# A change to a kernel

A Trainium2 kernel in Tile. Each change is traced through the code before it is run; then its result is given, and at the end why.

## The inputs

From the reference program:

~~~python
D_MODEL = 1024
BATCH = 1
SEQ = 512
DEPTH = 1
HEAD_DIM = 64
N_ATT_HEADS = 12
ATT_WIDTH = N_ATT_HEADS * HEAD_DIM
DILATED_PATTERNS = ((128, 1), (512, 4), (2048, 16))
ATT_BLOCK = 128
SSM_EXPAND = 2
SSM_INNER = SSM_EXPAND * D_MODEL
SSM_HEAD_DIM = 64
SSM_HEADS = SSM_INNER // SSM_HEAD_DIM
SSM_GROUPS = 8
SSM_STATE = 128
SSM_CONV = 4
SSM_CHUNK = 128
CONV_DIM = SSM_INNER + 2 * SSM_GROUPS * SSM_STATE
FFN_HIDDEN = 4 * D_MODEL
N_BRANCHES = 2
IN_SPLITS = (ATT_WIDTH, ATT_WIDTH, ATT_WIDTH, SSM_INNER, CONV_DIM, SSM_HEADS, N_BRANCHES * D_MODEL)
IN_PROJ_WIDTH = sum(IN_SPLITS)
RMS_EPS = 1e-6
D_MIX = D_MODEL
D_CONV = D_MIX // 2
D_RET = D_MIX - D_CONV
N_RET_HEADS = 4
RET_HEAD_DIM = D_RET // N_RET_HEADS
CONV_WIDTH = 31
CHUNK = 128
D_FF = ((8 * D_MODEL // 3 + 255) // 256) * 256
D_PLE = 256
ROPE_BASE = 10000.0
EPS = 1e-6
D_IN = 2 * D_CONV + 4 * D_RET
_drawn_inputs = setup_inputs
def setup_inputs(seed=0):
    out = dict(first_inputs(seed))
    for name, value in second_inputs(seed + 1).items():
        if name != "x":
            out[name + "_2"] = value
    return out
def setup_inputs(seed=0):
    import zlib
    import numpy as np
    out = dict(_drawn_inputs(seed))
    spreads = {}
    factors = {'b_gate': 8.0,
     'mix_pre_norm_2': 6.559,
     'conv_dw_b_2': 22.25,
     'conv_ln_w_2': 46.185,
     'conv_ln_b_2': 46.036,
     'mix_post_norm_2': 33.197,
     'ffn_pre_norm_2': 41.984,
     'ffn_post_norm_2': 174.815,
     'ple_post_norm_2': 200.0}
    for name, (base, spread) in spreads.items():
        noise = np.random.default_rng([zlib.crc32(name.encode()), seed]).standard_normal(out[name].shape)
        drawn = base * np.exp(spread * noise) if base else spread * noise
        out[name] = __import__('jax').numpy.asarray(drawn.astype(out[name].dtype))
    for name, factor in factors.items():
        out[name] = (out[name] * factor).astype(out[name].dtype)
    return out
~~~

## The kernel

This version passes the check below. Parts that the changes do not touch are left out, as marked.

~~~python
from contextlib import ExitStack
from types import SimpleNamespace
import concourse.bass as bass
import concourse.tile as tile
from concourse import mybir
from concourse._compat import with_exitstack
F32 = mybir.dt.float32
F32R = mybir.dt.float32r
AF = mybir.ActivationFunctionType
ALU = mybir.AluOpType
PSUM = bass.MemoryType.PSUM
P = 128
S = 512
D = 1024
NT = S // P
KD = D // P
EPS = 1e-6
Q0, K0, V0, Z0 = 0, 768, 1536, 2304
XBC0, B0, C0, DT0, G0 = 4352, 6400, 7424, 8448, 8480
N_HEADS = 12
GROUPS = 8
RET_SCALE = 128.0 ** -0.5
CONV2 = 31
D_FF2 = 2816
def alibi():
    def pow2(m):
        start = 2.0 ** (-8.0 / m)
        return [start ** (i + 1) for i in range(m)]
    return pow2(8) + pow2(16)[0::2][:4]
# ... lines 30 to 47 left out
    half = 64
# ... lines 49 to 59 left out
RET_CD = [(1.0 - 2.0 ** (-5.0 - h)) ** 128 for h in range(4)]
# ... lines 61 to 69 left out
):
    nc = tc.nc
    act, dve, pool, pe, dma = nc.scalar, nc.vector, nc.gpsimd, nc.tensor, nc.sync
    const = ctx.enter_context(tc.tile_pool(name="const", bufs=1))
    wp = ctx.enter_context(tc.tile_pool(name="wp", bufs=1))
    wrp = ctx.enter_context(tc.tile_pool(name="wrp", bufs=2))
    wsp = ctx.enter_context(tc.tile_pool(name="wsp", bufs=6))
    nbp = ctx.enter_context(tc.tile_pool(name="nbp", bufs=2))
    smp = ctx.enter_context(tc.tile_pool(name="smp", bufs=4))
    psp = ctx.enter_context(tc.tile_pool(name="psp", bufs=8, space=PSUM))
    def ps_tile(name):
        return psp.tile([P, 512], F32, tag="ps", name=name)
    def dump(name, ap):
        if dbg is not None and name in dbg:
            nc.sync.dma_start(dbg[name], ap)
    N = SimpleNamespace(extra=None, slots=0, pools=0)
    state = SimpleNamespace(clock=0.0, inside=False)
    L_SSD = (4.0, 7.0, 8.0, 7.0)
    L_ATT = (3.0, 5.0, 1.5, 3.0)
    tasks = []
    def cost(us):
        state.clock += us
    def run_stage(t):
        state.inside = True
        try:
            lat = next(t.gen)
            t.ready = state.clock + lat if lat >= 0 else t.ready - lat
        except StopIteration:
            t.done = True
            tasks.remove(t)
        state.inside = False
    def poll():
        if state.inside:
            return
        for t in list(tasks):
            while not t.done and t.ready <= state.clock and (t.after is None or t.after.done):
                run_stage(t)
    def side(gen, delay=0.0, after=None):
        t = SimpleNamespace(gen=gen, ready=state.clock + delay, done=False, after=after)
        tasks.append(t)
        return t
    def require(*ts):
        for t in ts:
            while not t.done:
                live = [q for q in tasks if q.after is None or q.after.done]
                nxt = min(live, key=lambda q: q.ready)
                state.clock = max(state.clock, nxt.ready)
                run_stage(nxt)
    def free_size(ap):
        n = 1
        for d in ap.shape[1:]:
            n *= d
        return n
    def mm(o, lhsT, rhs, start, stop):
        n, m = free_size(o), free_size(lhsT)
        if lhsT.dtype == F32R:
            cost(max(n, 256) / 2400.0)
        else:
            cost(max(4 * n, 256) / 2400.0 * (0.55 if m <= 64 else 1.0))
        pe.matmul(o, lhsT=lhsT, rhs=rhs, start=start, stop=stop)
    def tr(o, i, idn):
        cost(0.109)
        pe.transpose(o, i, idn)
    c0_sb = const.tile([P, 3 * P + 32 + P + 16], F32, name="c0_sb")
    dma.dma_start(c0_sb[:, 0:P], c0[:, 0:P])
    ident = c0_sb[:, 0:P]
    triu = c0_sb[:, P:2 * P]
    ones = c0_sb[:, 2 * P:3 * P]
    sel = const.tile([64, 32], F32R, name="sel")
    ones_r = const.tile([P, P], F32R, name="ones_r")
# ... lines 140 to 142 left out
    neghalf = const.tile([P, 1], F32, name="neghalf")
    dve.memset(neghalf, -0.5)
    eps_c = const.tile([P, 1], F32, name="eps_c")
    dve.memset(eps_c, EPS)
    def bcast_rows(v, n):
        return bass.AP(v.tensor, v.offset, [[0, P], [1, n]])
    def norm_vec(v, name):
        t = nbp.tile([P, D], F32, tag="nb", name=name)
        dma.dma_start(t, bcast_rows(v, D))
        return t
    def slot(name):
        N.slots += 1
        if N.extra is not None and N.slots % 8 >= 6:
            return N.extra.tile([P, 2, 1024], F32R, tag="wx", name=name)
        return wsp.tile([P, 2, 1024], F32R, tag="ws", name=name)
    lo_eng = {"e": dve}
    def split_weights(dst_hi, dst_lo, src):
        act.copy(dst_hi, src)
        lo_eng["e"].tensor_sub(dst_lo, src, dst_hi)
    def lo_on_pool(load):
        def f():
            lo_eng["e"] = pool
            r = load()
            lo_eng["e"] = dve
            return r
        return f
    def load_fm(pieces, nk, name):
        raw = wrp.tile([P, 2048], F32, tag="wr", name=f"{name}r")
# ... lines 171 to 176 left out
        slots = []
# ... lines 178 to 183 left out
    def load_tm(pieces, nk, per, name):
        raw = wrp.tile([P, 2048], F32, tag="wr", name=f"{name}r")
        width = sum(n for _, n in pieces)
        rv = raw[:, :nk * width].rearrange("p (k c) -> p k c", k=nk)
        c = 0
        for src, n in pieces:
            dma.dma_start(rv[:, :, c:c + n], src.rearrange("(k p) c -> p k c", p=P))
            c += n
        res = []
        for k in range(0, nk, per):
            m = min(per, nk - k)
            s = slot(f"{name}s{k}")
            v = s[:, :, :m * width].rearrange("p h (k c) -> p h k c", k=m)
            split_weights(v[:, 0], v[:, 1], rv[:, k:k + m, :])
            for j in range(m):
                res.append((v[:, 0, j, :], v[:, 1, j, :]))
        return res
    def fm_mm(ps, w, xf, ks, first=True, last=True, n0=0, n1=S):
        n = len(ks)
        for i, (kw, kx) in enumerate(ks):
            hi, lo = xf(kx, 0)[:, n0:n1], xf(kx, 1)[:, n0:n1]
            mm(ps[:, n0:n1], lhsT=w[:, 0, kw, :], rhs=hi, start=first and i == 0, stop=False)
            mm(ps[:, n0:n1], lhsT=w[:, 0, kw, :], rhs=lo, start=False, stop=False)
            mm(ps[:, n0:n1], lhsT=w[:, 1, kw, :], rhs=hi, start=False, stop=last and i == n - 1)
            poll()
    def tm_mm(ps, ws, xf, t, kx0=0, first=True, last=True):
        n = len(ws)
        for i, (hi, lo) in enumerate(ws):
            xh = xf(kx0 + i, 0)[:, t * P:(t + 1) * P]
            xl = xf(kx0 + i, 1)[:, t * P:(t + 1) * P]
            mm(ps, lhsT=xh, rhs=hi, start=first and i == 0, stop=False)
            mm(ps, lhsT=xh, rhs=lo, start=False, stop=False)
            mm(ps, lhsT=xl, rhs=hi, start=False, stop=last and i == n - 1)
            poll()
    def split_fm(dst, src):
        act.copy(dst[:, 0], src)
        dve.tensor_sub(dst[:, 1], src, dst[:, 0])
    units = []
    def unit(load, compute):
        units.append((load, compute))
    def step(fn):
        units.append((None, lambda _: fn()))
    AHEAD = 2
# ... lines 227 to 242 left out
    def rstd_of(parts, name):
        v = smp.tile([P, 1], F32, tag="ms", name=f"{name}v")
        if len(parts) == 2:
            dve.tensor_scalar(v, parts[0], parts[1], EPS, op0=ALU.add, op1=ALU.add)
        else:
            dve.tensor_scalar(v, parts[0], 1.0, EPS, op0=ALU.mult, op1=ALU.add)
        r = smp.tile([P, 1], F32, tag="rstd", name=f"{name}r")
        pool.tensor_tensor(r, v, neghalf, op=ALU.pow)
        return r
    def square_sum(src, junk, name):
        ss = smp.tile([P, 1], F32, tag="ss", name=f"{name}ss", bufs=8)
        act.activation(junk, src, AF.Square, scale=1.0 / 32.0, accum_out=ss)
        return ss
    def to_fm(src, u, t, name):
        for hf in range(2):
            ps = ps_tile(f"{name}{hf}")
            pv = ps.rearrange("p (k c) -> p k c", k=4)
            for k in range(4):
                tr(pv[:, k, :], src[:, (hf * 4 + k) * P:(hf * 4 + k + 1) * P], ident)
            sl = slice(hf * 4, hf * 4 + 4)
            act.copy(u[:, 0, sl, t * P:(t + 1) * P], pv)
            dve.tensor_sub(u[:, 1, sl, t * P:(t + 1) * P], pv, u[:, 0, sl, t * P:(t + 1) * P])
    def u_acc(u):
        return lambda k, hl: u[:, hl, k, :]
    up = ctx.enter_context(tc.tile_pool(name="up", bufs=1))
    spill = ctx.enter_context(tc.tile_pool(name="spill", bufs=1, space=bass.MemoryType.DRAM))
    wi = w_in[0]
    KK8 = [(k, k) for k in range(8)]
    held = {}
    def next_u(name):
        return up.tile([P, 2, KD, S], F32R, tag="U", name=name)
    def pools(stack, *specs):
        for name, bufs, *rest in specs:
            kw = {"side": rest[0]} if rest else {}
            N.pools += 1
            setattr(N, name, stack.enter_context(tc.tile_pool(name=f"{name}_{N.pools}", bufs=bufs, **kw)))
    def ld(w, c, n, r0=0, nk=8, name=""):
        return lambda: load_fm([(w[r0:r0 + nk * P, c:c + n], n)], nk, name)
    def ld2(a, b, name):
        return lambda: load_fm([a, b], 8, name)
    x_v = x[0].rearrange("(t p) d -> t p d", p=P)
    U = next_u("U1")
    XU = u_acc(U)
    u_ready = {}
    def norm_into(src, tmp, wb, u, t, name):
        ss = square_sum(src, tmp, name)
        r = rstd_of([ss], name)
        dve.scalar_tensor_tensor(tmp, src, r[:, 0:1], wb, op0=ALU.mult, op1=ALU.mult)
        yield 3.0
        to_fm(tmp, u, t, name)
    convT = const.tile([P, P], F32, name="convT")
    vecT = const.tile([P, 76], F32, name="vecT")
    dwT = const.tile([P, 124], F32, name="dwT")
    dskip = const.tile([P, 16], F32, name="dskip")
    dtb = const.tile([P, 32], F32, name="dtb")
    ea = const.tile([P, 32], F32, name="ea")
    vlds = ExitStack()
    vld = vlds.enter_context(tc.tile_pool(name="vld", bufs=1, side="right"))
    sv = SimpleNamespace()
    def load_vectors():
        dma.dma_start(c0_sb[:, P:], c0[:, P:])
        r0 = vld.tile([P, P], F32, name="r0")
        dma.dma_start(r0, conv_w[0].rearrange("t (b p) -> (t b) p", p=P))
        r1 = vld.tile([76, P], F32, name="r1")
# ... lines 307 to 311 left out
        r2 = vld.tile([124, P], F32, name="r2")
        dma.dma_start(r2, conv_dw_w_2[0].rearrange("t (b p) -> (t b) p", p=P))
        dcol = vld.tile([32, 1], F32, name="dcol")
# ... lines 315 to 317 left out
        sv.r0, sv.r1, sv.r2, sv.dcol = r0, r1, r2, dcol
    def small_vectors():
        r0, r1, r2, dcol = sv.r0, sv.r1, sv.r2, sv.dcol
# ... lines 321 to 325 left out
        dm = vld.tile([32, 16], F32, name="dm")
# ... lines 327 to 336 left out
    x0p = x0s.enter_context(tc.tile_pool(name="x0", bufs=4, side="right"))
    wb0 = nbp.tile([P, D], F32, tag="nb", name="wb_mix")
    xts = [x0p.tile([P, D], F32, tag="xt", name=f"x0_{t}") for t in range(NT)]
    dma.dma_start(xts[0], x_v[0])
    dma.dma_start(wb0, bcast_rows(norm_mix_pre_w, D))
    def first_norm(t):
        xn = x0p.tile([P, D], F32, tag="xn", name=f"xn_{t}", bufs=2)
        u_ready["U1", t] = side(norm_into(xts[t], xn, wb0, U, t, f"n0_{t}"))
    ph1 = ExitStack()
    dtp = ph1.enter_context(tc.tile_pool(name="dtp", bufs=1))
    acs = dtp.tile([P, NT, 32], F32, name="acs")
    dt_sb = dtp.tile([P, NT, 32], F32, name="dt_sb")
    wd = dtp.tile([P, NT, 32], F32, name="wd")
    etot = dtp.tile([P, NT, 32], F32, name="etot")
    A2 = dtp.tile([64, S], F32R, name="A2")
    att_dram = [spill.tile([P, S], F32, name=f"attd{m}") for m in range(KD)]
    gs_dram = [spill.tile([P, S], F32, name=f"gsd{m}") for m in range(KD)]
    att = ExitStack()
    ap_ = att.enter_context(tc.tile_pool(name="ap", bufs=1))
    qkp = att.enter_context(tc.tile_pool(name="qkp", bufs=2))
    scp = att.enter_context(tc.tile_pool(name="scp", bufs=2))
    c1_sb = ap_.tile([P, 2 * 896], F32, name="c1_sb")
    vT = ap_.tile([P, NT, 768], F32, name="vT")
    dtraw = ap_.tile([P, NT, 32], F32, name="dtraw")
    def dt_math():
        n = [P, NT, 32]
        def tmp(name):
            return ap_.tile(n, F32, name=name)
# ... lines 365 to 376 left out
        la = ap_.tile([P, NT, 2, 32], F32, name="la")
# ... lines 378 to 381 left out
        ps = ps_tile("dtps")
        pv = ps[:, 0:128].rearrange("p (c h) -> p c h", c=NT)
        pt = ps[:, 128:256].rearrange("p (c h) -> p c h", c=NT)
# ... lines 385 to 394 left out
        ah = ap_.tile([64, S], F32R, name="ah")
# ... lines 396 to 411 left out
    def v_compute1(ws):
        for t in range(NT):
            ps = ps_tile(f"v1_{t}")
            tm_mm(ps[:, 0:288], ws, XU, t)
            act.copy(vT[:, t, 512:768], ps[:, 0:256])
            dve.tensor_copy(dtraw[:, t, :], ps[:, 256:288])
        held["dt"] = side(dt_math())
    def load_v0():
        r = load_tm([(wi[0:512, V0:V0 + 512], 512)], 4, 2, "wv0")
        dma.dma_start(xts[1], x_v[1])
        r += load_tm([(wi[512:1024, V0:V0 + 512], 512)], 4, 2, "wv1")
        dma.dma_start(xts[2], x_v[2])
        dma.dma_start(xts[3], x_v[3])
        load_vectors()
        dma.dma_start(c1_sb, c1)
        return r
    def load_v1():
        r = []
        for j, (k0, nk) in enumerate(((0, 3), (3, 3), (6, 2))):
            rows = wi[k0 * P:(k0 + nk) * P]
            r += load_tm([(rows[:, V0 + 512:V0 + 768], 256), (rows[:, DT0:DT0 + 32], 32)], nk, nk, f"wv2{j}")
        return r
    unit(load_v0, v_compute0)
    unit(load_v1, v_compute1)
    AO = []
    slopes = alibi()
    OFF = [0, 128, 384, 768]
    def attention(qs, kk, kl, pr):
        ps_of = {}
        scs = []
        for e in range(2):
            h = 2 * pr + e
            G = scp.tile([P, 896], F32, tag="G", name=f"G{h}", bufs=1)
            dve.scalar_tensor_tensor(G, c1_sb[:, 0:896], -slopes[h], c1_sb[:, 896:1792], op0=ALU.mult, op1=ALU.add)
            sc = scp.tile([P, 1280], F32, tag=f"sc{e}", name=f"sc{h}", bufs=1)
            scs.append(sc)
            mx = smp.tile([P, NT], F32, tag="mx", name=f"mx{h}")
            ls = smp.tile([P, NT], F32, tag="ls", name=f"ls{h}")
# ... lines 450 to 473 left out
        for e in range(2):
# ... lines 475 to 478 left out
            PT = scp.tile([P, 1280], F32, tag=f"PT{e}", name=f"PT{h}", bufs=1)
# ... lines 480 to 495 left out
        ao = N.aop.tile([P, 2, S], F32R, tag="ao", name=f"ao{pr}")
        split_fm(ao, po)
        AO.append(ao)
    def qk_compute(pr):
        def f(ws):
            qs = [qkp.tile([P, S], F32R, tag=f"qs{e}", name=f"qs{pr}_{e}") for e in range(2)]
            kk = [qkp.tile([P, S], F32R, tag=f"kk{e}", name=f"kk{pr}_{e}") for e in range(2)]
            kl = qkp.tile([P, S], F32R, tag="kl", name=f"kl{pr}")
# ... lines 504 to 517 left out
    for pr in range(6):
        unit(ld2((wi[:, Q0 + pr * P:Q0 + (pr + 1) * P], P), (wi[:, K0 + pr * P:K0 + (pr + 1) * P], P), f"wqk{pr}"),
             qk_compute(pr))
    gt = {}
    def gate_compute(kind, i):
        def f(ws):
            for m in range(2):
# ... lines 525 to 527 left out
                if kind == 0:
                    t = N.gap.tile([P, S], F32, name=f"gt{blk}")
                else:
                    t = N.gp.tile([P, S], F32, tag="cv", name=f"gt{blk}")
# ... lines 532 to 534 left out
                else:
                    dma.dma_start(gs_dram[2 * i + m], t)
        return f
    def att_proj(i):
        def f(ws):
            require(*[held["att", pr] for pr in range(6)])
            for m in range(2):
                ps = ps_tile(f"ap{i}_{m}")
                fm_mm(ps, ws[m], lambda k, hl: AO[k][:, hl, :], [(k, k) for k in range(6)])
                t = gt[2 * i + m]
                dve.tensor_mul(t, ps, t)
                dma.dma_start(att_dram[2 * i + m], t)
        return f
    for i in range(4):
        unit(ld(wi, G0 + 256 * i, 256, name=f"wga{i}"), gate_compute(0, i))
    for i in range(4):
        unit(ld(w_att_proj[0], 256 * i, 256, nk=6, name=f"wap{i}"), att_proj(i))
    ssd = ExitStack()
    grp = ExitStack()
    def open_ssd():
        require(held["dt"])
        att.close()
        pools(ssd, ("yp", 8), ("accp", 1))
        N.ssm_acc = N.accp.tile([P, KD, S], F32, name="ssm_acc")
        pools(grp, ("gp", 2), ("g1", 1))
    step(open_ssd)
    Y = {}
    def conv_block(ps, blk, dst, name):
        acc = N.gp.tile([P, S], F32, tag="cv", name=f"cv{name}")
        act.activation(acc, ps, AF.Identity, scale=convT[:, 96 + blk:97 + blk], bias=conv_bT[:, blk:blk + 1])
        for j in range(1, 4):
            dve.scalar_tensor_tensor(acc[:, j:], ps[:, :S - j], convT[:, (3 - j) * 32 + blk:(3 - j) * 32 + blk + 1],
                                     acc[:, j:], op0=ALU.mult, op1=ALU.add)
        act.activation(dst, acc, AF.Silu)
    def ssd_group(g, xF, Bf, Cf, zs):
        gp, g1 = N.gp, N.g1
        hs = slice(4 * g, 4 * g + 4)
        xd = g1.tile([P, NT, 256], F32, tag="xd", name=f"xd{g}")
        xdd = g1.tile([P, 3, 256], F32, tag="xdd", name=f"xdd{g}")
        for cc in range(2):
            ps = ps_tile(f"xT{g}_{cc}")
            pv = ps.rearrange("p (c f) -> p c f", c=2)
            for c in range(2):
                for b in range(2):
                    tr(pv[:, c, b * P:(b + 1) * P], xF[:, b, (2 * cc + c) * P:(2 * cc + c + 1) * P], ident)
            p4 = ps.rearrange("p (c h q) -> p c h q", c=2, h=4)
            n = [P, 2, 4, 64]
            dve.tensor_tensor(xd[:, 2 * cc:2 * cc + 2].rearrange("p c (h q) -> p c h q", h=4), p4,
                              dt_sb[:, 2 * cc:2 * cc + 2, hs].unsqueeze(3).to_broadcast(n), op=ALU.mult)
            m = 2 - cc
            dve.tensor_tensor(xdd[:, 2 * cc:2 * cc + m].rearrange("p c (h q) -> p c h q", h=4), p4[:, 0:m],
                              wd[:, 2 * cc:2 * cc + m, hs].unsqueeze(3).to_broadcast([P, m, 4, 64]), op=ALU.mult)
        pb = ps_tile(f"bT{g}")
        for c in range(3):
            tr(pb[:, c * P:(c + 1) * P], Bf[:, c * P:(c + 1) * P], ident)
        BT = g1.tile([P, 384], F32, tag="BT", name=f"BT{g}")
        act.copy(BT, pb[:, 0:384])
        pc = ps_tile(f"cb{g}")
        for c in range(NT):
            sl = slice(c * P, (c + 1) * P)
            mm(pc[:, sl], lhsT=Bf[:, sl], rhs=Cf[:, sl], start=True, stop=True)
        cbm = g1.tile([P, NT, P], F32, tag="cbm", name=f"cbm{g}")
        dve.tensor_tensor(cbm, pc.rearrange("p (c l) -> p c l", c=NT), triu.unsqueeze(1).to_broadcast([P, NT, P]),
                          op=ALU.mult)
        def decays(b):
            Ms, Cs = [], []
            for e in range(2):
# ... lines 602 to 604 left out
                dec = gp.tile([P, NT, P], F32, tag="dec", name=f"dec{h}")
# ... lines 606 to 608 left out
                M = gp.tile([P, NT, P], F32, tag=f"M{e}", name=f"M{h}", bufs=1)
                dve.tensor_mul(M, dec, cbm)
                Cp = gp.tile([P, 384], F32, tag=f"Cp{e}", name=f"Cp{h}", bufs=1)
                act.activation(Cp, pr_[:, P:S], AF.Exp)
                pool.tensor_mul(Cp, Cp, Cf[:, P:S])
                Ms.append(M)
                Cs.append(Cp)
            return Ms, Cs
        nxt = decays(0)
        yield L_SSD[0]
        sa = ps_tile(f"sa{g}")
        sb = ps_tile(f"sb{g}")
# ... lines 621 to 623 left out
        pv = g1.tile([P, 3, 4, 64], F32, tag="pv", name=f"pv{g}")
        n = [P, 4, 64]
        act.copy(pv[:, 0], st[0].rearrange("p (h q) -> p h q", h=4))
        for c in (1, 2):
            dve.tensor_tensor(pv[:, c], pv[:, c - 1], etot[:, c, hs].unsqueeze(2).to_broadcast(n), op=ALU.mult)
            dve.tensor_add(pv[:, c], pv[:, c], st[c].rearrange("p (h q) -> p h q", h=4))
        yield L_SSD[1]
        ys = []
        for b in range(2):
# ... lines 633 to 647 left out
            yb = gp.tile([P, S], F32, tag="yb", name=f"yb{blk}")
            dve.scalar_tensor_tensor(yb, xF[:, b, :], dskip[:, blk:blk + 1], py, op0=ALU.mult, op1=ALU.add)
            dve.tensor_mul(yb, yb, zs[:, b, :])
            ys.append(yb)
            yield L_SSD[2] if b == 0 else 0.0
        sq = [gp.tile([P, S], F32, tag=f"sq{b}", name=f"sq{g}_{b}", bufs=1) for b in range(2)]
        for b in range(2):
            act.activation(sq[b], ys[b], AF.Square)
        pool.tensor_add(sq[0], sq[0], sq[1])
        yt = [N.yp.tile([P, 2, S], F32R, tag="y", name=f"y{2 * g + b}") for b in range(2)]
        sr = yt[1]
        split_fm(sr, sq[0])
        yield L_SSD[3]
        pn = ps_tile(f"gn{g}")
        mm(pn, lhsT=ones_r, rhs=sr[:, 0], start=True, stop=False)
# ... lines 663 to 666 left out
        for b in range(2):
            blk = 2 * g + b
            dve.scalar_tensor_tensor(ys[b], ys[b], ssm_wT[:, blk:blk + 1], rst, op0=ALU.mult, op1=ALU.mult)
            split_fm(yt[b], ys[b])
            Y[blk] = yt[b]
    def x_compute(g):
        def f(ws):
            xF = N.gp.tile([P, 2, S], F32, tag="xF", name=f"xF{g}")
            for b in range(2):
                ps = ps_tile(f"px{g}_{b}")
                fm_mm(ps, ws[b], XU, KK8)
                conv_block(ps, 2 * g + b, xF[:, b, :], f"x{g}{b}")
            held["x"] = xF
        return f
    def bc_compute(g):
        def f(ws):
            for j, nm in enumerate("BC"):
                t = N.gp.tile([P, S], F32, tag=nm, name=f"{nm}{g}")
                ps = ps_tile(f"p{nm}{g}")
                fm_mm(ps, ws[j], XU, KK8)
                conv_block(ps, 16 + 8 * j + g, t, f"{nm}{g}")
                held[nm] = t
        return f
    def z_compute(g):
        def f(ws):
            zs = N.gp.tile([P, 2, S], F32, tag="zs", name=f"zs{g}")
            for b in range(2):
                ps = ps_tile(f"pz{g}_{b}")
                fm_mm(ps, ws[b], XU, KK8)
                act.activation(zs[:, b, :], ps, AF.Silu)
            held["ssd", g] = side(ssd_group(g, held["x"], held["B"], held["C"], zs), 0.0, held.get(("ssd", g - 1)))
        return f
    def half_proj(i):
        def f(ws):
            require(*[held["ssd", g] for g in range(4)])
            for m in range(2):
                ps = ps_tile(f"sp{i}_{m}")
                fm_mm(ps, ws[m], lambda k, hl: Y[k][:, hl, :], KK8)
                act.copy(N.ssm_acc[:, 2 * i + m, :], ps)
        return f
    def gs_unit(i):
        unit(ld(wi, G0 + 1024 + 256 * i, 256, name=f"wgs{i}"), gate_compute(1, i))
    for g in range(GROUPS):
        unit(ld(wi, XBC0 + 256 * g, 256, name=f"wx{g}"), x_compute(g))
        unit(ld2((wi[:, B0 + g * P:B0 + (g + 1) * P], P), (wi[:, C0 + g * P:C0 + (g + 1) * P], P), f"wbc{g}"),
             bc_compute(g))
        if g == 4:
            gs_unit(0)
            for i in range(4):
                unit(ld(w_ssm_proj[0], 256 * i, 256, name=f"wsa{i}"), half_proj(i))
        unit(ld(wi, Z0 + 256 * g, 256, name=f"wz{g}"), z_compute(g))
    for i in range(1, 4):
        gs_unit(i)
    gts, outs, mxs, nts = ExitStack(), ExitStack(), ExitStack(), ExitStack()
    def open_mix():
        require(*[held["ssd", g] for g in range(4, 8)])
        grp.close()
        pools(outs, ("extra", 2, "right"))
        N.slots = 0
        pools(mxs, ("mixp", 8, "right"))
        pools(gts, ("gtp", 2))
    step(open_mix)
    MIX = []
    def ssm_proj(i):
        def f(ws):
            for m in range(2):
                b = 2 * i + m
                ga = N.gtp.tile([P, S], F32, tag="ga", name=f"ga{b}")
                dma.dma_start(ga, att_dram[b])
                gs = N.gtp.tile([P, S], F32, tag="gs", name=f"gs{b}")
                dma.dma_start(gs, gs_dram[b])
                ps = ps_tile(f"sq{b}")
                fm_mm(ps, ws[m], lambda k, hl: Y[8 + k][:, hl, :], KK8)
                acc = N.ssm_acc[:, b, :]
                dve.tensor_add(acc, ps, acc)
                dve.tensor_mul(acc, acc, gs)
                dve.tensor_add(acc, acc, ga)
                mx = N.mixp.tile([P, 2, S], F32R, tag="mix", name=f"mix{b}")
                split_fm(mx, acc)
                MIX.append(mx)
        return f
    for i in range(4):
        unit(ld(w_ssm_proj[0], 256 * i, 256, r0=1024, name=f"wsb{i}"), ssm_proj(i))
    H = []
    def open_out():
        gts.close()
        ssd.close()
        ph1.close()
        hp = ctx.enter_context(tc.tile_pool(name="hp", bufs=1))
        for t in range(NT):
            H.append(hp.tile([P, D], F32, name=f"h{t}"))
            dma.dma_start(H[t], x_v[t])
        pools(nts, ("ntp", 2), ("op", 1))
        N.wpost, N.wpre = norm_vec(norm_mix_post_w, "wpost1"), norm_vec(norm_ffn_pre_w, "wpre1")
        N.U = next_u("U2")
    step(open_out)
    def load_half(w, r0, nk, half, name):
        def f():
            r = []
            for k in range(0, nk, 4):
                m = min(4, nk - k)
                rows = w[r0 + k * P:r0 + (k + m) * P]
                r += load_tm([(rows[:, half * 512:(half + 1) * 512], 512)], m, 2, f"{name}_{half}_{k}")
            return r
        return f
    def finish(t, o, ss, wpre, u, name):
        r = rstd_of(ss, f"{name}p{t}")
        dve.scalar_tensor_tensor(H[t], o, r[:, 0:1], H[t], op0=ALU.mult, op1=ALU.add)
        src = H[t]
        if wpre is not None:
            s2 = square_sum(H[t], o, f"{name}q{t}")
            r = rstd_of([s2], f"{name}q{t}")
            dve.scalar_tensor_tensor(o, H[t], r[:, 0:1], wpre, op0=ALU.mult, op1=ALU.mult)
            src = o
        yield LAT_PRE if wpre is not None else LAT_RES
        to_fm(src, u, t, f"{name}f{t}")
    def evac_tm(o, ss, ps, t, half, first, last, name):
        if t not in o:
            o[t] = N.op.tile([P, D], F32, tag=f"o{t}", name=f"{name}o{t}")
        hs = slice(half * 512, (half + 1) * 512)
        sl = o[t][:, hs]
        if last:
            junk = N.ntp.tile([P, 512], F32, tag="junk", name=f"{name}j{half}{t}")
        if first and last:
            ss[t, half] = square_sum(ps, junk, f"{name}{half}{t}")
            dve.tensor_mul(sl, ps, N.wpost[:, hs])
        elif first:
            act.copy(sl, ps)
        else:
            dve.tensor_add(sl, ps, sl)
            if last:
                ss[t, half] = square_sum(sl, junk, f"{name}{half}{t}")
                dve.tensor_mul(sl, sl, N.wpost[:, hs])
    LAT_PRE, LAT_RES = 8.0, 4.0
    TILE_ORDER = ((0, 0), (0, 1), (1, 0), (1, 1), (0, 2), (0, 3), (1, 2), (1, 3))
    def tm_layer(w, slices, xf, key, name, between=None, drop_extra=False):
        o, ss = {}, {}
        last = len(slices) - 1
        def comp(si, half):
            k0, nk = slices[si]
            def f(ws):
                for t in range(NT):
                    ps = ps_tile(f"{name}{si}_{half}_{t}")
                    tm_mm(ps, ws, xf, t, kx0=k0)
                    evac_tm(o, ss, ps, t, half, si == 0, False, name)
            return f
        def comp_last(ws):
            k0, nk = slices[last]
            for half, t in TILE_ORDER:
                ps = ps_tile(f"{name}{last}_{half}_{t}")
                tm_mm(ps, ws[half * nk:(half + 1) * nk], xf, t, kx0=k0)
                evac_tm(o, ss, ps, t, half, last == 0, True, name)
                if half == 1:
                    u_ready[key, t] = side(finish(t, o[t], [ss[t, 0], ss[t, 1]], N.wpre, N.U, name))
        for si, (k0, nk) in enumerate(slices):
            if between is not None:
                between(si)
            loads = [load_half(w, k0 * P, nk, half, f"{name}w{si}") for half in range(2)]
            if si < last:
                for half in range(2):
                    unit(loads[half], comp(si, half))
            else:
                def load_last():
                    r = loads[0]() + loads[1]()
                    if drop_extra:
                        N.extra = None
                    return r
                unit(load_last, comp_last)
    def split_run(slots, key, name):
        xf = u_acc(N.U)
        pss = [ps_tile(f"{name}{m}") for m in range(len(slots))]
        for n0 in (0, 256):
            require(*[u_ready[key, t] for t in range(n0 // P, n0 // P + 2)])
            for m, w in enumerate(slots):
                fm_mm(pss[m], w, xf, KK8, n0=n0, n1=n0 + 256)
        return pss
    tm_layer(w_out[0], [(0, 8)], lambda k, hl: MIX[k][:, hl, :], "U2", "wo")
    ffn = ExitStack()
    R = {}
    def relu_sq(ps, m):
        rt = N.rtp.tile([P, S], F32, tag="rt", name=f"rt{m}")
        act.activation(rt, ps, AF.Relu)
        dve.tensor_mul(rt, rt, ps)
        r = N.rp.tile([P, 2, S], F32R, tag="r", name=f"r{m}")
        split_fm(r, rt)
        R[m] = r
    def open_ffn():
        mxs.close()
        pools(ffn, ("rp", 12), ("rtp", 2))
    def up_first(ws):
        open_ffn()
        for m, ps in enumerate(split_run(ws, "U2", "upf")):
            relu_sq(ps, m)
    def up_compute(i):
        def f(ws):
            for m in range(2):
                ps = ps_tile(f"up{i}_{m}")
                fm_mm(ps, ws[m], u_acc(N.U), KK8)
                relu_sq(ps, 2 * i + m)
        return f
    def up_between(si):
        n = {0: (2, 5), 1: (5, 9), 2: (9, 13), 3: (13, 16)}[si]
        if si == 0:
            unit(lambda: ld(w_up[0], 0, 256, name="wup0")() + ld(w_up[0], 256, 256, name="wup1")(), up_first)
        for i in range(*n):
            unit(ld(w_up[0], 256 * i, 256, name=f"wup{i}"), up_compute(i))
        if si == 3:
            step(next_ffn)
    def next_ffn():
        N.wpost, N.wpre = norm_vec(norm_ffn_post_w, "wpost2"), norm_vec(mix_pre_norm_2, "wpre2")
        N.U = next_u("U3")
    tm_layer(w_down[0], [(8 * s, 8) for s in range(4)], lambda k, hl: R[k][:, hl, :], "U3", "dn", between=up_between,
             drop_extra=True)
    w2 = w_in_2[0]
    b2, b2t = ExitStack(), ExitStack()
    PADC = CONV2 - 1
    YC, YR = {}, {}
    def open_b2():
        ffn.close()
        N.extra = None
        nts.close()
        outs.close()
        pools(b2, ("yrp", 8))
        pools(b2t, ("c2p", 1), ("cvp", 1), ("rqp", 2), ("rt1", 2))
        c2_sb = N.c2p.tile([P, 2052], F32, name="c2_sb")
        dma.dma_start(c2_sb, c2)
        N.COS, N.SIN = c2_sb[:, 0:512], c2_sb[:, 512:1024]
        N.DECT = [c2_sb[:, 1024 + h * P:1024 + (h + 1) * P] for h in range(4)]
        N.QDEC = [c2_sb[:, 1536 + h * P:1536 + (h + 1) * P] for h in range(4)]
        N.KDEC = [c2_sb[:, 2048 + h:2049 + h] for h in range(4)]
        N.u_cv = [N.cvp.tile([P, PADC + S], F32, name=f"ucv{b}") for b in range(4)]
        for b in range(4):
            dve.memset(N.u_cv[b][:, 0:PADC], 0.0)
        N.cacc = [N.cvp.tile([P, S], F32, name=f"cacc{b}") for b in range(4)]
        N.v2 = N.cvp.tile([P, NT, 512], F32, name="v2")
    def glu(b, pa, pb):
        sg = N.rt1.tile([P, S], F32, tag="sg", name=f"sg{b}")
        act.activation(sg, pb, AF.Sigmoid)
        dve.tensor_mul(N.u_cv[b][:, PADC:], pa, sg)
    NPT = 4
    CONV_STEP = 1.0
    def conv_taps():
        u_cv, cacc, rt1 = N.u_cv, N.cacc, N.rt1
        def wcol(k, b):
            return dwT[:, 4 * k + b:4 * k + b + 1]
        for b in range(4):
            if b == 2:
                while "u23" not in held:
                    yield 1.0
            act.activation(cacc[b], u_cv[b][:, PADC:], AF.Identity, scale=wcol(PADC, b), bias=dw_bT[:, b:b + 1])
            accp = rt1.tile([P, S], F32, tag="accp", name=f"accp{b}", bufs=1)
            done = 0
            n_dve = PADC - NPT
            for k in range(n_dve):
                dve.scalar_tensor_tensor(cacc[b], u_cv[b][:, k:k + S], wcol(k, b), cacc[b], op0=ALU.mult, op1=ALU.add)
                if (k + 1) * NPT // n_dve > done:
                    kp = n_dve + done
                    if done == 0:
                        act.activation(accp, u_cv[b][:, kp:kp + S], AF.Identity, scale=wcol(kp, b))
                    else:
                        prod = rt1.tile([P, S], F32, tag="prod", name=f"prod{b}_{kp}", bufs=1)
                        act.activation(prod, u_cv[b][:, kp:kp + S], AF.Identity, scale=wcol(kp, b))
                        pool.tensor_add(accp, accp, prod)
                    done += 1
                yield -CONV_STEP
            pool.tensor_add(cacc[b], cacc[b], accp)
            if b == 1:
                sm = u_cv[0][:, 0:S]
                pool.tensor_add(sm, cacc[0], cacc[1])
            elif b > 1:
                dve.tensor_add(sm, sm, cacc[b])
        yield 2.5
        ps = ps_tile("lnmu")
        mm(ps, lhsT=ones, rhs=sm, start=True, stop=True)
# ... lines 941 to 946 left out
        dve.tensor_add(sq[0], sq[0], sq[2])
        yield 5.5
        ps = ps_tile("lnvar")
        mm(ps, lhsT=ones, rhs=sq[0], start=True, stop=True)
        act.activation(sq[1], ps, AF.Ln, scale=1.0 / 512.0, bias=eps_c[:, 0:1])
        act.activation(sq[1], sq[1], AF.Exp, scale=-0.5)
        for b in range(4):
            dve.tensor_mul(cacc[b], cacc[b], sq[1])
            act.activation(cacc[b], cacc[b], AF.Silu, scale=ln_wT[:, b:b + 1], bias=ln_bT[:, b:b + 1])
            y = N.yrp.tile([P, 2, S], F32R, tag="yr", name=f"yc{b}")
            split_fm(y, cacc[b])
            YC[b] = y
    def u_first(ws):
        pss = split_run(ws, "U3", "u2f")
        open_b2()
        for b in range(2):
            glu(b, pss[b], pss[2 + b])
        held["conv"] = side(conv_taps(), 2.0)
    def u_second(ws):
        pss = []
        for m in range(4):
            ps = ps_tile(f"u2s{m}")
            fm_mm(ps, ws[m], u_acc(N.U), KK8)
            pss.append(ps)
        for b in range(2):
            glu(2 + b, pss[b], pss[2 + b])
        held["u23"] = True
    def ld_u(i):
        return lambda: (ld(w2, 256 * i, 256, name=f"w2a{i}")() + ld(w2, 512 + 256 * i, 256, name=f"w2b{i}")())
    unit(ld_u(0), u_first)
    unit(ld_u(1), u_second)
    def v2_compute(ws):
        for t in range(NT):
            ps = ps_tile(f"v2_{t}")
            tm_mm(ps, ws, u_acc(N.U), t)
            act.copy(N.v2[:, t, :], ps)
    def load_v2():
        return (load_tm([(w2[0:512, 2048:2560], 512)], 4, 2, "w2v0")
                + load_tm([(w2[512:1024, 2048:2560], 512)], 4, 2, "w2v1"))
    unit(lo_on_pool(load_v2), v2_compute)
    def rotary(dst, ps, name):
        tmp = N.rt1.tile([P, S], F32, tag="rtmp", name=f"rtmp{name}", bufs=1)
        act.copy(tmp[0:64], ps[64:128])
        act.copy(tmp[64:128], ps[0:64])
        dve.tensor_mul(dst, ps, N.COS)
        pool.tensor_mul(tmp, tmp, N.SIN)
        dve.tensor_add(dst, dst, tmp)
    def retention(h, q, k, sg):
        rt1 = N.rt1
        v = [N.v2[:, c, h * P:(h + 1) * P] for c in range(NT)]
        pk = ps_tile(f"kT{h}")
        for c in range(3):
            tr(pk[:, c * P:(c + 1) * P], k[:, c * P:(c + 1) * P], ident)
        kT = rt1.tile([P, 384], F32, tag="kT", name=f"kT{h}", bufs=1)
        act.activation(kT, pk[:, 0:384], AF.Identity, scale=N.KDEC[h])
        pss = ps_tile(f"rs{h}")
        for c in range(NT):
            sl = slice(c * P, (c + 1) * P)
            mm(pss[:, sl], lhsT=k[:, sl], rhs=q[:, sl], start=True, stop=True)
        sd = rt1.tile([P, NT, P], F32, tag="sd", name=f"sd{h}", bufs=1)
        dve.tensor_tensor(sd, pss.rearrange("p (c l) -> p c l", c=NT), N.DECT[h].unsqueeze(1).to_broadcast([P, NT, P]),
                          op=ALU.mult)
        qd = rt1.tile([P, 3, P], F32, tag="qd", name=f"qd{h}", bufs=1)
        pool.tensor_tensor(qd, q[:, P:S].rearrange("p (c l) -> p c l", c=3),
                           N.QDEC[h].unsqueeze(1).to_broadcast([P, 3, P]), op=ALU.mult)
        yield 1.5
        pst = ps_tile(f"rst{h}")
        for c in range(3):
            mm(pst[:, c * P:(c + 1) * P], lhsT=kT[:, c * P:(c + 1) * P], rhs=v[c], start=True, stop=True)
        st = rt1.tile([P, 3, P], F32, tag="st", name=f"st{h}", bufs=1)
        act.copy(st[:, 0], pst[:, 0:P])
        for c in (1, 2):
            dve.scalar_tensor_tensor(st[:, c], st[:, c - 1], RET_CD[h], pst[:, c * P:(c + 1) * P], op0=ALU.mult,
                                     op1=ALU.add)
        yield 2.5
        po = ps_tile(f"ro{h}")
        for c in range(NT):
            sl = slice(c * P, (c + 1) * P)
            mm(po[:, sl], lhsT=v[c], rhs=sd[:, c, :], start=True, stop=(c == 0))
            if c:
                mm(po[:, sl], lhsT=st[:, c - 1, :], rhs=qd[:, c - 1, :], start=False, stop=True)
        sq = rt1.tile([P, S], F32, tag="rsq", name=f"rsq{h}", bufs=1)
        act.activation(sq, po, AF.Square)
        ro = rt1.tile([P, S], F32, tag="rof", name=f"rof{h}", bufs=1)
        dve.tensor_mul(ro, po, sg)
        yield 1.5
        pn = ps_tile(f"rn{h}")
        mm(pn, lhsT=ones, rhs=sq, start=True, stop=True)
        act.activation(sq, pn, AF.Ln, scale=1.0 / 128.0, bias=eps_c[:, 0:1])
        act.activation(sq, sq, AF.Exp, scale=-0.5)
        pool.tensor_mul(ro, ro, sq)
        y = N.yrp.tile([P, 2, S], F32R, tag="yr", name=f"yr{h}")
        split_fm(y, ro)
        YR[h] = y
    def start_ret(h):
        held["ret", h] = side(retention(h, held["rq", h], held["rk", h], held["hg", h]), 4.0, held.get(("ret", h - 1)))
    def rqk_compute(h):
        def f(ws):
            q = N.rqp.tile([P, S], F32, tag="rq", name=f"rq{h}")
            k = N.rqp.tile([P, S], F32, tag="rk", name=f"rk{h}")
            for j, dst in enumerate((q, k)):
                ps = ps_tile(f"rqk{h}_{j}")
                fm_mm(ps, ws[j], u_acc(N.U), KK8)
                rotary(dst, ps, f"{h}{j}")
            held["rq", h], held["rk", h] = q, k
            if ("hg", h) in held:
                start_ret(h)
        return f
    def hg_compute(i):
        def f(ws):
            for m in range(2):
                h = 2 * i + m
                ps = ps_tile(f"hg{h}")
                fm_mm(ps, ws[m], u_acc(N.U), KK8)
                sg = N.rqp.tile([P, S], F32, tag="hg", name=f"hg{h}")
                act.activation(sg, ps, AF.Silu)
                held["hg", h] = sg
                if ("rq", h) in held:
                    start_ret(h)
        return f
    for i in range(2):
        unit(lo_on_pool(ld(w2, 2560 + 256 * i, 256, name=f"w2g{i}")), hg_compute(i))
        for h in (2 * i, 2 * i + 1):
            unit(ld2((w2[:, 1024 + h * P:1024 + (h + 1) * P], P), (w2[:, 1536 + h * P:1536 + (h + 1) * P], P),
                     f"w2qk{h}"), rqk_compute(h))
    def open_wo2():
        N.wpost, N.wpre = norm_vec(mix_post_norm_2, "wpost3"), norm_vec(ffn_pre_norm_2, "wpre3")
        N.U = next_u("U4")
    step(open_wo2)
    wo2 = w_out_2[0]
    o4, ss4, pw = {}, {}, {}
    WO2 = [(half, t) for half in range(2) for t in range(NT)]
    def load_wo2(r0):
        def f():
            r = []
            for half in range(2):
                r += load_tm([(wo2[r0:r0 + 512, half * 512:(half + 1) * 512], 512)], 4, 2, f"wo2{r0}_{half}")
            return r
        return f
    def wo2_ret(ws):
        xf = lambda k, hl: YR[k][:, hl, :]
        require(*[held["ret", h] for h in range(3)])
        for half, t in WO2[:6]:
            pw[half, t] = ps_tile(f"wo2_{half}_{t}")
            tm_mm(pw[half, t], ws[4 * half:4 * half + 3], xf, t, last=False)
        require(held["ret", 3])
        for half, t in WO2[:6]:
            tm_mm(pw[half, t], ws[4 * half + 3:4 * half + 4], xf, t, kx0=3, first=False, last=False)
        held["wo2"] = ws
    def wo2_conv(ws):
        require(held["conv"])
        b2t.close()
        pools(b2, ("ntp", 2))
        pools(ctx, ("op", 1, "right"))
        w_ret = held["wo2"]
        for half, t in TILE_ORDER:
            if (half, t) not in pw:
                pw[half, t] = ps_tile(f"wo2_{half}_{t}")
                tm_mm(pw[half, t], w_ret[4 * half:4 * half + 4], lambda k, hl: YR[k][:, hl, :], t, last=False)
            tm_mm(pw[half, t], ws[4 * half:4 * half + 4], lambda k, hl: YC[k][:, hl, :], t, first=False)
            evac_tm(o4, ss4, pw[half, t], t, half, True, True, "wo2")
            if half == 1:
                u_ready["U4", t] = side(finish(t, o4[t], [ss4[t, 0], ss4[t, 1]], N.wpre, N.U, "c"))
    unit(load_wo2(512), wo2_ret)
    unit(load_wo2(0), wo2_conv)
    f2 = ExitStack()
    R2 = {}
    def open_f2():
        b2.close()
        pools(ctx, ("ntp", 2), ("extra", 2))
        N.slots = 0
        pools(f2, ("rp2", 13), ("rtp2", 2))
    def gated(pg, pu, m):
        rt = N.rtp2.tile([P, S], F32, tag="rt2", name=f"rt2_{m}")
        act.activation(rt, pg, AF.Silu)
        dve.tensor_mul(rt, rt, pu)
        r = N.rp2.tile([P, 2, S], F32R, tag="r2", name=f"r2_{m}")
        split_fm(r, rt)
        R2[m] = r
    def ld_gu(m):
        return ld2((w_ffn_gate_2[0][:, m * P:(m + 1) * P], P), (w_ffn_up_2[0][:, m * P:(m + 1) * P], P), f"wgu{m}")
    def gu_first(ws):
        pss = split_run(ws, "U4", "guf")
        open_f2()
        for m in range(2):
            gated(pss[2 * m], pss[2 * m + 1], m)
    def gu_compute(m):
        def f(ws):
            pg = ps_tile(f"gg{m}")
            fm_mm(pg, ws[0], u_acc(N.U), KK8)
            pu = ps_tile(f"gu{m}")
            fm_mm(pu, ws[1], u_acc(N.U), KK8)
            gated(pg, pu, m)
        return f
    def pp_load():
        N.pt = N.rp2.tile([P, NT, 256], F32, tag="r2", name="pt")
        dma.dma_start(N.pt, p_2[0, 0].rearrange("(t p) d -> p t d", p=P))
    def pp_compute(ws):
        pT = []
        for k in range(2):
            ps = ps_tile(f"ppT{k}")
            for t in range(NT):
                tr(ps[:, t * P:(t + 1) * P], N.pt[:, t, k * P:(k + 1) * P], ident)
            v = N.rp2.tile([P, 2, S], F32R, tag="r2", name=f"pT{k}")
            split_fm(v, ps)
            pT.append(v)
        N.pp = [N.rp2.tile([P, D], F32, tag="r2", name=f"pp{t}") for t in range(NT)]
        for half in range(2):
            hs = slice(half * 512, (half + 1) * 512)
            for t in range(NT):
                ps = ps_tile(f"pp{half}{t}")
                tm_mm(ps, [(hi[:, hs], lo[:, hs]) for hi, lo in ws], lambda k, hl: pT[k][:, hl, :], t)
                act.copy(N.pp[t][:, hs], ps)
    def next_f2():
        N.wpost, N.wpre = norm_vec(ffn_post_norm_2, "wpost4"), None
        N.U = next_u("U5")
    def gu_between(si):
        n = {0: (2, 9), 1: (9, 17), 2: (17, 22)}[si]
        if si == 0:
            unit(lambda: ld_gu(0)() + ld_gu(1)(), gu_first)
        for m in range(*n):
            unit(ld_gu(m), gu_compute(m))
        if si == 2:
            step(next_f2)
            unit(lambda: load_tm([(w_ple_proj_2[0], D)], 2, 1, "wpp"), pp_compute)
        elif si == 1:
            step(pp_load)
    tm_layer(w_ffn_down_2[0], [(0, 8), (8, 8), (16, 6)], lambda k, hl: R2[k][:, hl, :], "U5", "d2",
             between=gu_between)
    out_v = out[0].rearrange("(t p) d -> t p d", p=P)
    o5, ss5 = {}, {}
    def open_ple():
        N.wpost = norm_vec(ple_post_norm_2, "wpost5")
    step(open_ple)
    def ple_compute(ws):
        for half, t in TILE_ORDER:
            if half == 0:
                require(u_ready["U5", t])
                o5[t] = N.op.tile([P, D], F32, tag=f"o{t}", name=f"pleo{t}")
                ss5[t] = []
            end = half == 1 and t == NT - 1
            for c0_, c1_ in (((512, 768), (768, 1024)) if end else ((half * 512, (half + 1) * 512),)):
                ps = ps_tile(f"ple{c0_}_{t}")
                w = slice(c0_ - half * 512, c1_ - half * 512)
                tm_mm(ps[:, 0:c1_ - c0_], [(hi[:, w], lo[:, w]) for hi, lo in ws[8 * half:8 * half + 8]], u_acc(N.U), t)
                sl = o5[t][:, c0_:c1_]
                act.activation(sl, ps[:, 0:c1_ - c0_], AF.Sigmoid)
                dve.tensor_mul(sl, sl, N.pp[t][:, c0_:c1_])
                junk = N.ntp.tile([P, 512], F32, tag="junk", name=f"plej{c0_}{t}")
                ss5[t].append(square_sum(sl, junk[:, 0:c1_ - c0_], f"ple{c0_}{t}"))
                dve.tensor_mul(sl, sl, N.wpost[:, c0_:c1_])
            if half == 1:
                parts = ss5[t]
                if end:
                    s01 = smp.tile([P, 1], F32, tag="ss", name="s01", bufs=8)
                    dve.tensor_add(s01, parts[0], parts[1])
                    parts = [s01, parts[2]]
                r = rstd_of(parts, f"e{t}")
                for hs in (slice(0, 512), slice(512, 1024)):
                    dve.scalar_tensor_tensor(H[t][:, hs], o5[t][:, hs], r[:, 0:1], H[t][:, hs], op0=ALU.mult, op1=ALU.add)
                    dma.dma_start(out_v[t][:, hs], H[t][:, hs])
    loads5 = [load_half(w_ple_gate_2[0], 0, 8, half, "wpg") for half in range(2)]
    unit(lambda: loads5[0]() + loads5[1](), ple_compute)
    run_units()
    f2.close()
_INS = ['x', 'norm_mix_pre_w', 'w_in', 'b_gate', 'conv_w', 'conv_b', 'dt_bias', 'a_log', 'd_skip', 'ssm_norm_w',
        'w_att_proj', 'w_ssm_proj', 'w_out', 'norm_mix_post_w', 'norm_ffn_pre_w', 'w_up', 'w_down',
        'norm_ffn_post_w', 'p_2', 'mix_pre_norm_2', 'w_in_2', 'conv_dw_w_2', 'conv_dw_b_2', 'conv_ln_w_2',
        'conv_ln_b_2', 'w_out_2', 'mix_post_norm_2', 'ffn_pre_norm_2', 'w_ffn_gate_2', 'w_ffn_up_2',
        'w_ffn_down_2', 'ffn_post_norm_2', 'w_ple_gate_2', 'w_ple_proj_2', 'ple_post_norm_2']
_OUTS = [((1, 512, 1024), 'float32')]
def kernel(**inputs):
# ... lines 1219 to 1227 left out
    for name, a in given.items():
        arrays[f"in_{name}_dram"] = a
        args.append(nc.dram_tensor(f"in_{name}_dram", a.shape, _mybir.dt.from_np(a.dtype), kind="ExternalInput").ap())
    for i, (shape, dtype) in enumerate(_OUTS):
        dt = _mybir.dt.from_np(_np.dtype(dtype))
        args.append(nc.dram_tensor(f"out_{i}_dram", shape, dt, kind="ExternalOutput").ap())
# ... lines 1234 to 1239 left out
~~~

## The check

Each version is built for the chip and then run in the instruction-level simulator with its race detector on. The run must end, and the outputs must be finite and agree with the reference within bounds. A version can fail by a data race, a semaphore race, a deadlock, NaN or inf, wrong values, a read of memory that it has not written, or a refusal by the build. The simulator fills memory that was never written with NaN and refuses most reads of bytes that still belong to an earlier tile. Tile gives a tile its slot at its first write; tiles of one tag take their slots in the order in which the code first writes them, while other ready work may be reordered; a deadlock over slots is found when the kernel is built.

## Change 1, to the kernel above

~~~diff
--- before.py
+++ after.py
@@ -899,6 +899,8 @@
             dve.memset(N.u_cv[b][:, 0:PADC], 0.0)
         N.cacc = [N.cvp.tile([P, S], F32, name=f"cacc{b}") for b in range(4)]
         N.v2 = N.cvp.tile([P, NT, 512], F32, name="v2")
+        N.pt = nbp.tile([P, D], F32, tag="nb", name="pt")
+        dma.dma_start(N.pt.rearrange("p (t d) -> p t d", t=NT), p_2[0, 0].rearrange("(t p) d -> p t d", p=P))
     def glu(b, pa, pb):
         sg = N.rt1.tile([P, S], F32, tag="sg", name=f"sg{b}")
         act.activation(sg, pb, AF.Sigmoid)
@@ -1048,6 +1050,8 @@
                 ps = ps_tile(f"rqk{h}_{j}")
                 fm_mm(ps, ws[j], u_acc(N.U), KK8)
                 rotary(dst, ps, f"{h}{j}")
+            if h == 3:
+                held["pT"] = side(pp_transpose())
             held["rq", h], held["rk", h] = q, k
             if ("hg", h) in held:
                 start_ret(h)
@@ -1069,6 +1073,29 @@
         for h in (2 * i, 2 * i + 1):
             unit(ld2((w2[:, 1024 + h * P:1024 + (h + 1) * P], P), (w2[:, 1536 + h * P:1536 + (h + 1) * P], P),
                      f"w2qk{h}"), rqk_compute(h))
+    pp_dram = [spill.tile([P, D], F32, name=f"ppd{t}") for t in range(NT)]
+    def pp_transpose():
+        N.pT = []
+        for k in range(2):
+            ps = ps_tile(f"ppT{k}")
+            for t in range(NT):
+                tr(ps[:, t * P:(t + 1) * P], N.pt[:, t * 256 + k * P:t * 256 + (k + 1) * P], ident)
+            v = N.yrp.tile([P, 2, S], F32R, tag="yr", name=f"pT{k}")
+            split_fm(v, ps)
+            N.pT.append(v)
+        yield 0.0
+    def pp_compute(ws):
+        require(held["pT"])
+        pT = N.pT
+        for half in range(2):
+            hs = slice(half * 512, (half + 1) * 512)
+            for t in range(NT):
+                ps = ps_tile(f"pp{half}{t}")
+                tm_mm(ps, [(hi[:, hs], lo[:, hs]) for hi, lo in ws], lambda k, hl: pT[k][:, hl, :], t)
+                o = N.rt1.tile([P, S], F32, tag="sg", name=f"ppo{half}{t}")
+                act.copy(o, ps)
+                dma.dma_start(pp_dram[t][:, hs], o)
+    unit(lambda: load_tm([(w_ple_proj_2[0], D)], 2, 1, "wpp"), pp_compute)
     def open_wo2():
         N.wpost, N.wpre = norm_vec(mix_post_norm_2, "wpost3"), norm_vec(ffn_pre_norm_2, "wpre3")
         N.U = next_u("U4")
@@ -1115,7 +1142,7 @@
         b2.close()
         pools(ctx, ("ntp", 2), ("extra", 2))
         N.slots = 0
-        pools(f2, ("rp2", 13), ("rtp2", 2))
+        pools(f2, ("rp2", 12), ("rtp2", 2))
     def gated(pg, pu, m):
         rt = N.rtp2.tile([P, S], F32, tag="rt2", name=f"rt2_{m}")
         act.activation(rt, pg, AF.Silu)
@@ -1139,24 +1166,9 @@
             gated(pg, pu, m)
         return f
     def pp_load():
-        N.pt = N.rp2.tile([P, NT, 256], F32, tag="r2", name="pt")
-        dma.dma_start(N.pt, p_2[0, 0].rearrange("(t p) d -> p t d", p=P))
-    def pp_compute(ws):
-        pT = []
-        for k in range(2):
-            ps = ps_tile(f"ppT{k}")
-            for t in range(NT):
-                tr(ps[:, t * P:(t + 1) * P], N.pt[:, t, k * P:(k + 1) * P], ident)
-            v = N.rp2.tile([P, 2, S], F32R, tag="r2", name=f"pT{k}")
-            split_fm(v, ps)
-            pT.append(v)
         N.pp = [N.rp2.tile([P, D], F32, tag="r2", name=f"pp{t}") for t in range(NT)]
-        for half in range(2):
-            hs = slice(half * 512, (half + 1) * 512)
-            for t in range(NT):
-                ps = ps_tile(f"pp{half}{t}")
-                tm_mm(ps, [(hi[:, hs], lo[:, hs]) for hi, lo in ws], lambda k, hl: pT[k][:, hl, :], t)
-                act.copy(N.pp[t][:, hs], ps)
+        for t in range(NT):
+            dma.dma_start(N.pp[t], pp_dram[t])
     def next_f2():
         N.wpost, N.wpre = norm_vec(ffn_post_norm_2, "wpost4"), None
         N.U = next_u("U5")
@@ -1168,8 +1180,6 @@
             unit(ld_gu(m), gu_compute(m))
         if si == 2:
             step(next_f2)
-            unit(lambda: load_tm([(w_ple_proj_2[0], D)], 2, 1, "wpp"), pp_compute)
-        elif si == 1:
             step(pp_load)
     tm_layer(w_ffn_down_2[0], [(0, 8), (8, 8), (16, 6)], lambda k, hl: R2[k][:, hl, :], "U5", "d2",
              between=gu_between)
~~~

### Trace

**Step 1. Hunks in order.**
- `open_b2`: `N.pt` becomes an "nb" tile (bufs=2, [P, 1024] F32), filled by DMA from `p_2`.
- `rqk_compute`: at h == 3, registers the side task `pp_transpose` before `start_ret(3)`.
- New `pp_dram` (4 DRAM tiles), `pp_transpose` (two "ps" banks, two "yr" tiles), and `pp_compute` (8 "ps" tiles, 8 "sg" tiles, stores to DRAM). Its unit precedes `open_wo2`.
- `rp2` goes from 13 to 12 bufs.
- `pp_load` now allocates `N.pp` and loads it from `pp_dram`; the old compute goes, and the call moves to si == 2.

**Step 2. Does the "nb" tile displace a live vector?** The order of the tag is wpost2, wpre2, pt, wpost3, wpre3. `split_run(ws, "U3", ...)` requires all four U3 finishes before `open_b2()`, so the readers of wpost2 and wpre2 are already written. wpre3 comes after `require(held["pT"])`, hence after pt's transposes. The view `t * 256 + k * P` matches the load's (t d) layout. This closes.

**Step 3. DRAM, "sg" and rp2.** Each `pp_dram[t]` half is stored before `pp_load` reads the whole tile, and both are Tile tiles, so the dependency is tracked with a semaphore. "sg" has two slots and each `o` ends with its store; `b2t.close()` comes later. At the end rp2 needs six R2 tiles plus four pp tiles, 10 of 12. ACT reads PSUM and writes SBUF legally; the DMA touches SBUF and DRAM only. Nothing fails here.

**Step 4. How many "yr" tiles?** `pools(b2, ("yrp", 8))` is unchanged. The users are yc0..3, yr0..3 and now pT0, pT1: ten tiles over eight slots. YC and YR are read by `wo2_ret` and `wo2_conv`, after `pp_compute`. So pT0 and pT1 must both be among the first eight written, or pT1 waits on tiles read only later. The position is set by the printed clock.

**Step 5. Clock from the end of `u_first` (= 0).** A 512-column F32R matmul costs 512/2400 = 0.2133. `u_second` has 96 of these, v2 96, hg0, rqk0, rqk1, hg1 and rqk2 48 each: 432, or 92.16. One retention costs 0.327 + 0.853 (stage 1), 0.64, 1.493 and 0.853, together 4.167. ret0 and ret1 finish before rqk2 ends, adding 8.33. So rqk2 ends at about 100.49 and ret2 is ready at 104.49.

`conv_taps` starts at 2.0 and yields -1.0 for 26 taps in each of 4 blocks, so its 105th run is ready at 106.0. u23 is held long before block 2.

**Step 6. Polls in rqk3, one every 0.64 plus side costs.**
- Poll 7 at 104.97: ret2 stage 1, clock 106.15, ready 107.65.
- Poll 8 at 106.79: conv finishes its taps, `yield 2.5`, ready 109.29.
- Poll 10 at 108.07: ret2 stage 2, clock 108.71, ready 111.21.
- Poll 11 at 109.35: lnmu, cost 0.853, clock 110.21, `yield 5.5`, ready 115.71.
- Poll 13 at 111.49: ret2 stage 3, clock 112.98, ready 114.48.
- Poll 16 (the last) at 114.90: conv is not ready; ret2's final stage writes yr2, clock 115.75.

Then `side(pp_transpose())` is registered with ready 115.75, while conv stands at 115.71. `require` picks `min(live, key=lambda q: q.ready)`, which is conv; a poll would also take conv first, as it is earlier in `tasks`. Conv's last stage writes yc0..3.

The order of "yr" is therefore yr0, yr1, yr2, yc0..3, pT0, pT1, yr3: pT0 is eighth and pT1 ninth. The margin is about 0.05. Lines 941 to 946 and `run_units` are left out; an extra cost there could shift this, and none is assumed.

**Step 7. Can pT1 get a slot by reordering?** yr0..2 and yc0..3 are released only after the wo2 matmuls, whose "ps" tiles follow the eight of `pp_compute` in the tag. Each pp bank holds until its group ends, and every group needs pT1 at i = 1. So the pp banks are never evacuated before pT1 exists.

The other candidate is pT0: its release needs the i = 0 matmuls of all eight groups. Might these run ahead in eight banks? ppT1's bank is still held, because `split_fm(v, ps)` into pT1 has not run. That leaves seven banks for eight groups, so the eighth group cannot start and pT0 keeps a reader. ret3's banks drain by themselves and give no help.

The cycle is: pT1 waits for a "yr" slot; pT0 waits for the eighth pp bank; that bank waits for a group to finish or for ppT1 to be evacuated; both wait for pT1.

**Step 8. Would another order be safe?** With conv after `pp_transpose`, pT would be within the first eight, and later yr/yc tiles could wait for pT to be released by `pp_compute`, holding no PSUM themselves. So the outcome hangs on Step 6, not on the pool size alone.

**Step 9. PSUM and races.** The transposes are full-bank fp32 into separate column blocks, and each pp group starts with `start=True`. Tile orders bank users. No race or wrong value appears.

**Step 10. Weighing.** The only fault found is the ten-tile demand on eight "yr" slots, with pT1 ninth by the printed clock. It would be found as a slot deadlock when the kernel is built. The doubt is the thin clock margin and the omitted lines. The forecast is a deadlock.

Verdict before the run: it deadlocks (chance of passing: 25 in 100).

### Result

The version deadlocked.

~~~text
DeadlockException: Deadlock detected!
Tile wgu0r_9900 (needed by I-9901, InstDMACopy from kernel.py::175) is waiting for a slot of tag 'wr' of pool 'wrp' (bufs=2); all of that tag's slots are held by wo20_0r_9716, wo20_1r_9724.
Tile wo20_0s0_9718 (needed by I-9719, InstTensorCopy from kernel.py::160) is waiting for a slot of tag 'ws' of pool 'wsp' (bufs=6); all of that tag's slots are held by wo2512_0s0_9572, wo2512_0s2_9575, wo2512_1s0_9580, wo2512_1s2_9583, wpps0_9484, wpps1_9487.
Tile wpost4_12332 (needed by I-12333, InstDMACopy from kernel.py::151) is waiting for a slot of tag 'nb' of pool 'nbp' (bufs=2); all of that tag's slots are held by wpost3_9895, wpre3_9897.
Tile pT1_9769 (needed by I-9770, InstTensorCopy from kernel.py::219) is waiting for a slot of tag 'yr' of pool 'yrp_14' (bufs=8); all of that tag's slots are held by pT0_9761, yc0_9738, yc1_9743, yc2_9748, yc3_9753, yr0_9363, yr1_9472, yr2_9707.
Tile rn3_9874 (needed by I-9875, InstMatmult from kernel.py::129) is waiting for a slot of tag 'ps' of pool 'psp' (bufs=8); all of that tag's slots are held by pp00_9772, pp01_9782, pp02_9807, pp03_9817, pp10_9835, pp11_9845, pp12_9867, ppT1_9764.
If the tiles on a line above must be live at the same time, raise bufs= for their tag or give some of them another tag.
  line 1244, in kernel: with _tile.TileContext(nc, schedule_with_timeline_sim=True) as tc:
~~~

## Trying a fix

Step 7's cycle: pT1 waits on "yr", whose eight slots hold pT0, yc0 to yc3 and yr0 to yr2; seven pp tiles and ppT1 hold "ps". A repair must take pT off "yr" order; "nb" slots are equally large and idle then, needing no space.

~~~diff
--- before.py
+++ after.py
@@ -1081,5 +1081,5 @@
             for t in range(NT):
                 tr(ps[:, t * P:(t + 1) * P], N.pt[:, t * 256 + k * P:t * 256 + (k + 1) * P], ident)
-            v = N.yrp.tile([P, 2, S], F32R, tag="yr", name=f"pT{k}")
+            v = nbp.tile([P, 2, S], F32R, tag="nb", name=f"pT{k}")
             split_fm(v, ps)
             N.pT.append(v)
~~~

"yr" returns to eight tiles for eight slots. The "nb" order becomes wpost2, wpre2, pt, pT0, pT1, wpost3, wpre3: pT0 follows wpre2, whose readers are done, and pT1 follows pt, whose last transposes precede its first write. Sizes match, so no space is added. wpost3 and wpre3 wait only for pp matmuls, whose banks now drain through "sg". The remaining risk is a fault in the later pp_dram reload that the deadlock hid. Chance of passing: 88 in 100.

The patched version passed the check.

The run confirms that the deadlock is gone and no later fault shows; the patched version was not run on a chip. "slots are equally large and idle then" is false for one slot: `pt` holds it until its transposes. The patch cures the fault, but `wpost3` and `wpre3` now wait for the `pp` matmuls that read `pT0` and `pT1`. "A repair must take pT off "yr" order" is too strong: raising "yr" to ten slots, untried, would give each of the ten tiles its own slot, if other pools gave up room for its 8 KiB more per partition.

## Why change 1 failed

The deciding rule is that tiles of one tag are first written, and so given slots, in code order; it comes from the check's text, and the message agrees with it. Before the change, `pools(b2, ("yrp", 8))` had exactly eight users, `yc0` to `yc3` and `yr0` to `yr3`, so none of them waited for another's release. `pT0` and `pT1` took their slots from tag "r2".

On a chip. The build stops while the instructions are being ordered, so no program exists and nothing reaches a chip.

The trace in hindsight. Steps 4, 6 and 7 decided it, and the message confirms the order that they gave; the clock figures recount, 115.71 against 115.75.

Step 7 is false in "ret3's banks drain by themselves and give no help": `rn3` itself is waiting for a bank. Its "pT0 waits for the eighth pp bank" skips that `rn3` stands before `pp13` in the tag.

Step 6 rested on the left-out `run_units` and the left-out lines of `conv_taps`; the result settles that doubt. Step 8's other order was not run. The patched version leaves that order open too: with eight users left in "yr", the thin margin no longer matters to that tag.

To carry over. When a change adds tiles to a tag so that they outnumber its slots, list the tag's tiles in first-write order and check that each tile beyond the slots can get one without its own consumer having run. Include the PSUM banks that this consumer holds.
